# Conditioning vectors: cross-partition sum moved from selector matmuls to vector transpose, reduce and one small matmul

A Trainium2 kernel in Tile, reviewed for correctness before it was run.

## The reference

~~~python
import jax, jax.numpy as jnp
from jax import lax
import numpy as np
D_MODEL = 1024
BATCH = 1
SEQ = 512
DEPTH = 1
DEC_BATCH = 1
DEC_SEQ = 32
PAST_LEN = 512
CHUNK = 64
D_MIX = D_MODEL
RET_WIDTH = D_MIX // 2
RET_HEADS = 4
RET_DK = RET_WIDTH // RET_HEADS
RET_DV = RET_WIDTH // RET_HEADS
RET_ROPE_BASE = 10000.0
ATT_WIDTH = D_MIX - RET_WIDTH
ATT_HEADS = 8
ATT_DH = ATT_WIDTH // ATT_HEADS
ATT_ROT = ATT_DH // 4
IDX_HEADS = 8
IDX_DH = 64
IDX_ROT = IDX_DH // 4
TOPK_MAX = 256
ROPE_THETA = 500000.0
Q_BLOCK = 128
D_FF = 2816
LN_EPS = 1e-5
ALPHA = (2.0 * DEPTH) ** 0.25
BETA = (8.0 * DEPTH) ** -0.25
NEG = -1e30
IN_SIZES = (RET_WIDTH, RET_WIDTH, RET_HEADS * RET_DV, RET_HEADS * RET_DV,
            ATT_WIDTH, ATT_WIDTH, ATT_WIDTH, IDX_HEADS * IDX_DH, IDX_DH, IDX_HEADS)
IN_BETA = (1.0, 1.0, BETA, 1.0, 1.0, 1.0, BETA, 1.0, 1.0, 1.0)
D_IN = sum(IN_SIZES)
kernel_name = "hybrid_retention_dsa_streaming_encoder_step"
F32 = jnp.float32
def layer_norm(x, g, b):
    xf = x.astype(F32)
    mu = jnp.mean(xf, -1, keepdims=True)
    var = jnp.mean(jnp.square(xf - mu), -1, keepdims=True)
    return ((xf - mu) * lax.rsqrt(var + LN_EPS)).astype(x.dtype) * g + b
def head_norm(x):
    xf = x.astype(F32)
    mu = jnp.mean(xf, -1, keepdims=True)
    var = jnp.mean(jnp.square(xf - mu), -1, keepdims=True)
    return (xf - mu) * lax.rsqrt(var + LN_EPS)
def rope_angles(pos, rot_dim, base):
    inv = 1.0 / (base ** (jnp.arange(0, rot_dim, 2, dtype=F32) / rot_dim))
    ang = pos.astype(F32)[:, None] * inv[None, :]
    return jnp.cos(ang), jnp.sin(ang)
def apply_rope(x, cos, sin):
    r = 2 * cos.shape[-1]
    if x.ndim == 4:
        cos, sin = cos[:, None, :], sin[:, None, :]
    xf = x.astype(F32)
    x1, x2, xp = xf[..., : r // 2], xf[..., r // 2: r], xf[..., r:]
    return jnp.concatenate([x1 * cos - x2 * sin, x2 * cos + x1 * sin, xp], -1).astype(x.dtype)
def modulate(x, shift, scale):
    return x * (1.0 + scale[:, None, :]) + shift[:, None, :]
def post_norm(x, out, gate, weight, g, b):
    return layer_norm(ALPHA * x + weight * gate[:, None, :] * out, g, b)
def swiglu(h, w_gate, w_up, w_down):
    a = jnp.einsum('btd,df->btf', h, w_gate)
    u = jnp.einsum('btd,df->btf', h, w_up)
    return jnp.einsum('btf,fd->btd', jax.nn.silu(a) * u, w_down)
def mixer_inputs(h, pos, w_in):
    B, T, _ = h.shape
    z = jnp.einsum('btd,de->bte', h, w_in)
    split_points = [int(s) for s in np.cumsum(IN_SIZES)[:-1]]
    rq, rk, rv, rg, aq, ak, av, iq, ik, iw = jnp.split(z, split_points, axis=-1)
    rcos, rsin = rope_angles(pos, RET_DK, RET_ROPE_BASE)
    acos, asin = rope_angles(pos, ATT_ROT, ROPE_THETA)
    icos, isin = rope_angles(pos, IDX_ROT, ROPE_THETA)
    rq = apply_rope(rq.reshape(B, T, RET_HEADS, RET_DK), rcos, rsin)
    rk = apply_rope(rk.reshape(B, T, RET_HEADS, RET_DK), rcos, rsin) * (RET_DK ** -0.5)
    rv = rv.reshape(B, T, RET_HEADS, RET_DV)
    rg = rg.reshape(B, T, RET_HEADS, RET_DV)
    aq = apply_rope(aq.reshape(B, T, ATT_HEADS, ATT_DH), acos, asin)
    ak = apply_rope(ak.reshape(B, T, ATT_HEADS, ATT_DH), acos, asin)
    av = av.reshape(B, T, ATT_HEADS, ATT_DH)
    iq = apply_rope(iq.reshape(B, T, IDX_HEADS, IDX_DH), icos, isin)
    ik = apply_rope(ik, icos, isin)
    iw = iw * (IDX_HEADS ** -0.5)
    return rq, rk, rv, rg, aq, ak, av, iq, ik, iw
def retention_log_decay():
    return jnp.log(1.0 - 2.0 ** (-5.0 - jnp.arange(RET_HEADS, dtype=F32)))
def retention_chunk(S, q, k, v):
    lg = retention_log_decay()
    C = q.shape[1]
    n = jnp.arange(C, dtype=F32)
    rel = n[:, None] - n[None, :]
    D = jnp.where(rel[None] >= 0, jnp.exp(lg[:, None, None] * jnp.maximum(rel, 0.0)[None]), 0.0)
    qf, kf, vf = q.astype(F32), k.astype(F32), v.astype(F32)
    scores = jnp.einsum('bnhd,bmhd->bhnm', qf, kf) * D[None]
    inner = jnp.einsum('bhnm,bmhe->bnhe', scores, vf)
    cross = jnp.einsum('bnhd,bhde->bnhe', qf, S) * jnp.exp(lg[None, :] * (n[:, None] + 1.0))[None, :, :, None]
    decay_k = jnp.exp(lg[None, :] * (C - 1.0 - n)[:, None])
    S_new = jnp.exp(lg * C)[None, :, None, None] * S + jnp.einsum('bmhd,mh,bmhe->bhde', kf, decay_k, vf)
    return S_new, inner + cross
def retention_prompt(q, k, v):
    B, T, H, dk = q.shape
    nc = T // CHUNK
    def to_chunks(a):
        return a.reshape(B, nc, CHUNK, *a.shape[2:]).swapaxes(0, 1)
    S0 = jnp.zeros((B, H, dk, RET_DV), F32)
    S, o = lax.scan(lambda s, qkv: retention_chunk(s, *qkv), S0, (to_chunks(q), to_chunks(k), to_chunks(v)))
    return S, o.swapaxes(0, 1).reshape(B, T, H, RET_DV)
def dsa_attend(q, iq, iw, qpos, k, v, ik, topk):
    L = k.shape[1]
    s = jnp.einsum('bqhd,bsd->bqhs', iq.astype(F32), ik.astype(F32)) * (IDX_DH ** -0.5)
    index_score = jnp.einsum('bqh,bqhs->bqs', iw.astype(F32), jax.nn.relu(s))
    limit = (qpos // CHUNK + 1) * CHUNK
    admissible = jnp.arange(L, dtype=jnp.int32)[None, :] < limit[:, None]
    index_score = jnp.where(admissible[None], index_score, NEG)
    _, idx = lax.top_k(index_score, topk)
    valid = idx < limit[None, :, None]
    kg = jax.vmap(lambda kk, ii: kk[ii])(k, idx)
    vg = jax.vmap(lambda vv, ii: vv[ii])(v, idx)
    logits = jnp.einsum('bqhd,bqkhd->bqhk', q.astype(F32), kg.astype(F32)) * (ATT_DH ** -0.5)
    logits = jnp.where(valid[:, :, None, :], logits, NEG)
    p = jax.nn.softmax(logits, axis=-1)
    return jnp.einsum('bqhk,bqkhd->bqhd', p, vg.astype(F32)).astype(q.dtype)
def dsa_prompt(q, k, v, iq, ik, iw):
    B, T = q.shape[:2]
    nb = T // Q_BLOCK
    topk = min(TOPK_MAX, T // 4)
    def blocks(a):
        return a.reshape(B, nb, Q_BLOCK, *a.shape[2:]).swapaxes(0, 1)
    qpos = jnp.arange(T, dtype=jnp.int32).reshape(nb, Q_BLOCK)
    o = lax.map(lambda a: dsa_attend(a[0], a[1], a[2], a[3], k, v, ik, topk),
                (blocks(q), blocks(iq), blocks(iw), qpos))
    return o.swapaxes(0, 1).reshape(B, T, ATT_HEADS, ATT_DH)
def encoder_layer(x, c, w_cond, b_cond, f1_gate, f1_up, f1_down, ln1_g, ln1_b, w_in, w_out, ln2_g, ln2_b,
                  f2_gate, f2_up, f2_down, ln3_g, ln3_b, past):
    B, T, _ = x.shape
    mod = jnp.einsum('bd,de->be', jax.nn.silu(c), w_cond) + b_cond
    sh1, sc1, gt1, sh2, sc2, gt2, sh3, sc3, gt3 = jnp.split(mod, 9, axis=-1)
    x = post_norm(x, swiglu(modulate(x, sh1, sc1), f1_gate, f1_up, f1_down), 1.0 + gt1, 0.5, ln1_g, ln1_b)
    h = modulate(x, sh2, sc2)
    if past is None:
        pos = jnp.arange(T, dtype=jnp.int32)
    else:
        past_k, past_v, past_ik, ret_s0 = past
        pos = past_k.shape[1] + jnp.arange(T, dtype=jnp.int32)
    rq, rk, rv, rg, aq, ak, av, iq, ik, iw = mixer_inputs(h, pos, w_in)
    if past is None:
        ret_s, o_ret = retention_prompt(rq, rk, rv)
        o_att = dsa_prompt(aq, ak, av, iq, ik, iw)
    else:
        ret_s, o_ret = retention_chunk(ret_s0.astype(F32), rq, rk, rv)
        k_all = jnp.concatenate([past_k, ak], axis=1)
        v_all = jnp.concatenate([past_v, av], axis=1)
        ik_all = jnp.concatenate([past_ik, ik], axis=1)
        L = k_all.shape[1]
        o_att = dsa_attend(aq, iq, iw, pos, k_all, v_all, ik_all, min(TOPK_MAX, L // 4))
    o_ret = (head_norm(o_ret) * jax.nn.silu(rg.astype(F32))).astype(x.dtype).reshape(B, T, RET_WIDTH)
    mixed = jnp.concatenate([o_ret, o_att.reshape(B, T, ATT_WIDTH)], axis=-1)
    x = post_norm(x, jnp.einsum('btm,md->btd', mixed, w_out), 1.0 + gt2, 1.0, ln2_g, ln2_b)
    x = post_norm(x, swiglu(modulate(x, sh3, sc3), f2_gate, f2_up, f2_down), 1.0 + gt3, 0.5, ln3_g, ln3_b)
    return x, (ak, av, ik, ret_s.astype(x.dtype))
def setup_inputs(seed: int = 0) -> dict:
    key = jax.random.key(seed)
    ks = jax.random.split(key, 32)
    nrm = jax.random.normal
    d_in_scale = jnp.asarray(np.concatenate([np.full((s,), b, np.float32) for s, b in zip(IN_SIZES, IN_BETA)]))
    return {
        'x_prompt': nrm(ks[0], (BATCH, SEQ, D_MODEL), F32),
        'x_sample': nrm(ks[1], (DEC_BATCH, DEC_SEQ, D_MODEL), F32),
        'c_prompt': nrm(ks[2], (BATCH, D_MODEL), F32),
        'c_sample': nrm(ks[3], (DEC_BATCH, D_MODEL), F32),
        'cache_k': nrm(ks[4], (DEPTH, DEC_BATCH, PAST_LEN, ATT_HEADS, ATT_DH), F32),
        'cache_v': nrm(ks[5], (DEPTH, DEC_BATCH, PAST_LEN, ATT_HEADS, ATT_DH), F32),
        'cache_idx_k': nrm(ks[6], (DEPTH, DEC_BATCH, PAST_LEN, IDX_DH), F32),
        'state_ret': nrm(ks[7], (DEPTH, DEC_BATCH, RET_HEADS, RET_DK, RET_DV), F32),
        'w_cond': nrm(ks[8], (DEPTH, D_MODEL, 9 * D_MODEL), F32) * (0.1 * D_MODEL ** -0.5),
        'b_cond': nrm(ks[9], (DEPTH, 9 * D_MODEL), F32) * 0.01,
        'ffn1_w_gate': nrm(ks[10], (DEPTH, D_MODEL, D_FF), F32) * D_MODEL ** -0.5,
        'ffn1_w_up': nrm(ks[11], (DEPTH, D_MODEL, D_FF), F32) * D_MODEL ** -0.5,
        'ffn1_w_down': nrm(ks[12], (DEPTH, D_FF, D_MODEL), F32) * (BETA * D_FF ** -0.5),
        'ln1_g': 1.0 + 0.02 * nrm(ks[13], (DEPTH, D_MODEL), F32),
        'ln1_b': 0.02 * nrm(ks[14], (DEPTH, D_MODEL), F32),
        'w_in': nrm(ks[15], (DEPTH, D_MODEL, D_IN), F32) * (D_MODEL ** -0.5) * d_in_scale,
        'w_out': nrm(ks[16], (DEPTH, D_MIX, D_MODEL), F32) * (BETA * D_MIX ** -0.5),
        'ln2_g': 1.0 + 0.02 * nrm(ks[17], (DEPTH, D_MODEL), F32),
        'ln2_b': 0.02 * nrm(ks[18], (DEPTH, D_MODEL), F32),
        'ffn2_w_gate': nrm(ks[19], (DEPTH, D_MODEL, D_FF), F32) * D_MODEL ** -0.5,
        'ffn2_w_up': nrm(ks[20], (DEPTH, D_MODEL, D_FF), F32) * D_MODEL ** -0.5,
        'ffn2_w_down': nrm(ks[21], (DEPTH, D_FF, D_MODEL), F32) * (BETA * D_FF ** -0.5),
        'ln3_g': 1.0 + 0.02 * nrm(ks[22], (DEPTH, D_MODEL), F32),
        'ln3_b': 0.02 * nrm(ks[23], (DEPTH, D_MODEL), F32),
    }
def reference(x_prompt, x_sample, c_prompt, c_sample, cache_k, cache_v, cache_idx_k, state_ret,
              w_cond, b_cond, ffn1_w_gate, ffn1_w_up, ffn1_w_down, ln1_g, ln1_b, w_in, w_out, ln2_g, ln2_b,
              ffn2_w_gate, ffn2_w_up, ffn2_w_down, ln3_g, ln3_b):
    y_prompt, y_sample = x_prompt, x_sample
    st_p, st_s = [], []
    for l in range(DEPTH):
        params = (w_cond[l], b_cond[l], ffn1_w_gate[l], ffn1_w_up[l], ffn1_w_down[l], ln1_g[l], ln1_b[l],
                  w_in[l], w_out[l], ln2_g[l], ln2_b[l], ffn2_w_gate[l], ffn2_w_up[l], ffn2_w_down[l],
                  ln3_g[l], ln3_b[l])
        y_prompt, sp = encoder_layer(y_prompt, c_prompt, *params, past=None)
        y_sample, ss = encoder_layer(y_sample, c_sample, *params,
                                     past=(cache_k[l], cache_v[l], cache_idx_k[l], state_ret[l]))
        st_p.append(sp)
        st_s.append(ss)
    new_k_prompt = jnp.stack([s[0] for s in st_p])
    new_v_prompt = jnp.stack([s[1] for s in st_p])
    new_idx_k_prompt = jnp.stack([s[2] for s in st_p])
    state_ret_prompt = jnp.stack([s[3] for s in st_p])
    new_k_sample = jnp.stack([s[0] for s in st_s])
    new_v_sample = jnp.stack([s[1] for s in st_s])
    new_idx_k_sample = jnp.stack([s[2] for s in st_s])
    state_ret_sample = jnp.stack([s[3] for s in st_s])
    return (y_prompt, y_sample, new_k_prompt, new_v_prompt, new_idx_k_prompt, state_ret_prompt,
            new_k_sample, new_v_sample, new_idx_k_sample, state_ret_sample)
_drawn_inputs = setup_inputs
def setup_inputs(seed=0):
    import zlib
    import numpy as np
    out = dict(_drawn_inputs(seed))
    spreads = {}
    factors = {'ln2_g': 2.846, 'ln2_b': 2.875, 'ln3_g': 2.819, 'ln3_b': 2.91}
    for name, (base, spread) in spreads.items():
        noise = np.random.default_rng([zlib.crc32(name.encode()), seed]).standard_normal(out[name].shape)
        drawn = base * np.exp(spread * noise) if base else spread * noise
        out[name] = __import__('jax').numpy.asarray(drawn.astype(out[name].dtype))
    for name, factor in factors.items():
        out[name] = (out[name] * factor).astype(out[name].dtype)
    return out
~~~

## The kernel before

This version passed the check below.

Parts that the change does not touch are left out, as marked.

~~~python
import math
from contextlib import ExitStack
import numpy as np
import concourse.bass as bass
import concourse.tile as tile
from concourse import mybir
from concourse._compat import with_exitstack
F32 = mybir.dt.float32
FR = mybir.dt.float32r
I32 = mybir.dt.int32
AF = mybir.ActivationFunctionType
ALU = mybir.AluOpType
NOSYNC = mybir.DependencyInfo(mybir.DependencyClass.NoSync, mybir.DependencyReason.DATA)
P = 128
D = 1024
ND = D // P
TP = 512
TS = 32
T = TP + TS
HT = T // 2
FF = 2816
NF = FF // P
ALPHA = 2.0 ** 0.25
EPS = 1e-5
NEG = -1e30
MARK = -3.4e38
GAM = [1.0 - 2.0 ** (-5.0 - h) for h in range(4)]
HALVES = ((0, HT), (HT, T))
SEGS = ((((0, HT), 0),), (((HT, TP), 0), ((TP, T), 1)))
DOWN_G = ((0, 8), (8, 15), (15, 22))
AHEAD = 3
@with_exitstack
def encoder_layer_kernel(ctx, tc, xT, cT, wc1, w_cond, b_condT, lnp, w_gu1, w_dn1, w_in, w_out, w_gu2, w_dn2,
                         ckT, cv, cikT, s0, cmat, ropes, dec, csm,
                         yT, akT, avT, ikT, st_p, st_s):
    nc = tc.nc
    ctx.enter_context(nc.allow_low_precision("operands are split exactly into two float32r parts"))
    const = ctx.enter_context(tc.tile_pool(name="const", bufs=1))
    up = ctx.enter_context(tc.tile_pool(name="up", bufs=35))
    wr = ctx.enter_context(tc.tile_pool(name="wr", bufs=3))
    wh = ctx.enter_context(tc.tile_pool(name="wh", bufs=5))
    sp = ctx.enter_context(tc.tile_pool(name="sp", bufs=4))
    sm = ctx.enter_context(tc.tile_pool(name="sm", bufs=4))
    pp = ctx.enter_context(tc.tile_pool(name="pp", bufs=4, space=bass.MemoryType.PSUM))
    def unit(name, dt=F32):
        return up.tile([P, 2, T], dt, name=name, tag="u")
    def scr(name, shape=None, dt=F32):
        return sp.tile(shape or [P, T], dt, name=name, tag="s", bufs=4)
    def half_scr(name, shape=None):
        return sp.tile(shape or [P, HT], F32, name=name, tag="t", bufs=4)
    def bank(tag, name):
        return pp.tile([P, 512], F32, name=name, tag=tag, bufs=dict(a=3, l=2, t=2, o=1)[tag])
    last = {}
    def ordered(kind, r):
        if kind in last:
            tc.add_manual_dep(r.ins, last[kind], NOSYNC, reason="order of issue")
        last[kind] = r.ins.name
    def load(*a):
        ordered("load", nc.sync.dma_start(*a))
    def mm(*a, **kw):
        ordered("pe", nc.tensor.matmul(*a, **kw))
    def turned(*a):
        ordered("pe", nc.tensor.transpose(*a))
    jobs = []
    flags = set()
    now = [0]
    def resume(job, base):
        n = next(job, None)
        if n is not None:
            jobs.append((base + n, job))
    def spawn(job):
        resume(job, now[0] + 1)
    def tick():
        now[0] += 1
        due = [j for t, j in jobs if t <= now[0]]
        jobs[:] = [x for x in jobs if x[0] > now[0]]
        for job in due:
            resume(job, now[0])
    c_sb = const.tile([P, ND, 2], F32, name="c_sb")
    load(c_sb, cT)
    cm = const.tile([P, 2 * P + 32], F32, name="cm")
    ident, ones, e0 = cm[:, 0:P], cm[:, P:2 * P], cm[:, 2 * P:]
    bc = const.tile([P, 72], F32, name="bc")
    modT = const.tile([P, 2, 72], F32, name="modT")
    lp = const.tile([P, 6, ND], F32, name="lp")
    cz = const.tile([P, ND, 32], F32, name="cz")
    nc.vector.memset(cz, 0.0)
    ct = const.tile([P, ND, 2], F32, name="ct")
    nc.scalar.activation(ct, c_sb, AF.Tanh, scale=0.5)
    nc.vector.tensor_scalar(ct, ct, 0.5, 0.5, op0=ALU.mult, op1=ALU.add)
    nc.vector.tensor_mul(cz[:, :, 0:2], ct, c_sb)
    def mod(r, m):
        return modT[:, r, 8 * m:8 * m + 8]
    def fetch_w(src, n, name):
        raw = wr.tile([P, ND, P], F32, name=f"wr_{name}", tag="wr")
        load(raw[:, :n, :], src)
        return raw
    def split_w(raw, n, name, lo_eng=None, pool=None, pin=False, src=None):
        if pool is None:
            hl = wh.tile([P, 2, ND, P], FR, name=f"wh_{name}", tag="wh")
            hi, lo = hl[:, 0], hl[:, 1]
        else:
            hi, lo = (pool.tile([P, ND, P], FR, name=f"wu_{name}", tag="u") for _ in range(2))
        c = nc.scalar.copy(hi[:, :n, :], raw[:, :n, :])
        if pin:
            tc.keep_in_program_order(c)
        if src is not None and lo_eng is None:
            nc.scalar.mul(lo[:, :n, :], hi[:, :n, :].bitcast(F32), -1.0)
            nc.gpsimd.dma_start(lo[:, :n, :], src, accum_op=ALU.add)
        else:
            (lo_eng or nc.gpsimd).tensor_tensor(lo[:, :n, :], raw[:, :n, :], hi[:, :n, :].bitcast(F32), op=ALU.subtract)
        return hi, lo
    def mm3(ps, hl, k, act, a, b, start, stop):
        hi, lo = hl
        mm(ps, hi[:, k, :], act[:, 0, a:b], start=start, stop=False)
        mm(ps, hi[:, k, :], act[:, 1, a:b], start=False, stop=False)
        mm(ps, lo[:, k, :], act[:, 0, a:b], start=False, stop=stop)
    stream = []
    split = []
    def ensure(n):
# ... lines 121 to 165 left out
    def proj_residual(act, xr, coef, order, finish, need=(), ahead={}):
        last = order[-1][2] - 1
        hls, banks, left = {}, {}, {}
        Q = scr("Q", [P, 2, HT])
        S = scr("S", [P, 2, HT])
        def shift(i):
# ... lines 172 to 176 left out
            pr = sp.tile([P, HT], FR, name="shr", tag="t", bufs=4)
            nc.scalar.copy(pr, Si)
            yield 2
            pc = bank("t", "shp")
            mm(pc[:, :HT], onesr, pr, start=True, stop=True)
            c = half_scr("shc")
            nc.scalar.copy(c, pc[:, :HT])
            cb = c.unsqueeze(1).to_broadcast([P, 2, HT])
            for j in range(4):
                nc.vector.tensor_tensor(xr[j][:, :, a:b], xr[j][:, :, a:b], cb, op=ALU.subtract)
# ... lines 187 to 237 left out
    def ln_half(xr, S, Q, i):
        a, b = HALVES[i]
        pm = bank("t", "pm")
        mm(pm[:, :HT], ones, S[:, i], start=True, stop=True)
        pv = bank("t", "pv")
        mm(pv[:, :HT], ones, Q[:, i], start=True, stop=True)
        z = half_scr("lnz")
        y = sp.tile([P, HT], F32, name="lny", tag="rs", bufs=2)
# ... lines 246 to 248 left out
        def centre(j, mean=m):
            x = xr[j][:, :, a:b]
            nc.vector.tensor_tensor(x, x, mean[:, :HT].unsqueeze(1).to_broadcast([P, 2, HT]), op=ALU.subtract)
        q = 0.375 + 35.0 / 128.0 * 9e-4
        v = pv[:, :HT]
# ... lines 254 to 289 left out
    def residual_next(xr, rs, al, j):
        for i, (a, b) in enumerate(HALVES):
            rb = rs[i].unsqueeze(1).to_broadcast([P, 2, HT])
            tc.keep_in_program_order(nc.gpsimd.tensor_tensor(xr[j][:, :, a:b], xr[j][:, :, a:b], rb, op=ALU.mult))
        for d in (2 * j, 2 * j + 1):
            tc.keep_in_program_order(nc.scalar.activation(xv(xr, d), xv(xr, d), AF.Identity, bias=al[1][:, d:d + 1],
                                                          scale=al[0][:, d:d + 1]))
    def small(name):
        return const.tile([P, ND], F32, name=name)
    def mod_consts(n, msh, msc, lg, lb):
        G, B = [], []
# ... lines 301 to 321 left out
    DN = [(d, *g, i) for d in range(6) for g in DOWN_G for i in range(2)]
    DN += [(6, 0, 8, 0), (6, 0, 8, 1), (6, 8, 15, 0), (6, 15, 22, 0)] + [(7, *g, 0) for g in DOWN_G]
    DN += [(6, *g, 1) for g in ((8, 12), (12, 15), (15, 18), (18, 22))] + [(7, *g, 1) for g in DOWN_G]
    OUT = [(d, 0, 8, i) for i in range(2) for d in range(ND)]
# ... lines 326 to 333 left out
    for c in range(4):
        queue_w(w_in[c], lo_eng=nc.gpsimd if c else nc.vector, pool=up)
    for c in [4] + [17 + hh + 4 * j for hh in range(4) for j in range(3)] + [
            5 + c + 4 * j for c in range(4) for j in range(3)] + [29, 30, 31, 32]:
        queue_w(w_in[c])
    for d in range(ND):
        queue_w(w_out[d], lo_eng=nc.vector if d % 2 else None, pool=up if d > 3 else None)
    for which in range(2):
        queue_w(w_gu2[0, which], pool=up)
    queue_w(w_gu2[1, 0])
    queue_w(w_gu2[1, 1], pool=up)
    queue_ffn(w_gu2, w_dn2, 2)
    xr = [unit(f"xr{j}") for j in range(4)]
    h = new_h("h1_")
    g1 = const.tile([P, 2, ND], F32, name="g1")
    sts = [([None, None], {}) for _ in range(2)]
    ACC = ((0, 0, 0, "a"), (0, 0, 1, "a"), (0, 1, 0, "a"), (0, 1, 1, "o"), (1, 0, 0, "t"), (1, 0, 1, "t"), (1, 1, 0, "l"))
# ... lines 351 to 362 left out
    for d in range(ND):
        for q in range(2):
            wcs.append(up.tile([P, 4, 256], F32, name="wc1", tag="u"))
            load(wcs[-1], wc1[d, q])
        if d == 0:
            load(cm, cmat)
            load(bc, b_condT)
            load(lp, lnp)
        if d % 2 == 0:
# ... lines 372 to 374 left out
    def pinned(r):
        tc.keep_in_program_order(r)
    def c1_part(pc, d, q):
        w = wcs[2 * d + q]
        for k in range(4):
            for e in range(2):
                j = 2 * (k % 2) + e
                mm(pc[32 * j:32 * j + 32, 0:P], cz[:, 4 * q + k, :], w[:, k, P * e:P * e + P],
                   start=(q == 0 and k < 2), stop=(q == 1 and k > 1), tile_position=(0, 32 * j), skip_group_check=True)
    zeros = unit("zeros")
    nc.gpsimd.memset(zeros[:, 0, 0:256], 0.0)
    idle = bank("l", "idle")
    def spin(n):
        for _ in range(n):
            mm(idle[:, 0:256], zeros[:, 0, 0:P], zeros[:, 0, 0:256], start=True, stop=True)
    spin(4)
    c1b = bank("l", "c1")
    for d in range(ND):
        if d in (1, 2, 3):
            spin((4, 2, 6)[d - 1])
        pc = c1b[:, 2 * P * (d % 2):2 * P * (d % 2) + 2 * P]
        c1_part(pc, d, 0)
        c1_part(pc, d, 1)
        me = half_scr("me", [P, P])
        pinned(nc.scalar.copy(me, pc[:, 0:P]))
        if d in (0, 1, 2, 7):
            n = min(d, 3)
            sts[n // 2][0][n % 2] = split_w(raws[n], ND, "gu_e", nc.vector if n in (1, 2) else None,
                                            up if n < 2 else None, True)
        for n in range(2, len(ACC)):
            catch_up(n, d - (n // 2 if n < 6 else 8))
        turned(pc[:, P:2 * P], me, ident)
        v = pc[:, P:2 * P].rearrange("p (k e z) -> p k e z", k=2, z=32)
        m = modT[:, :, 0:16].rearrange("p r (e x) -> p e r x", e=2)[:, :, :, d]
        bb = bc[:, 0:16].rearrange("p (e x) -> p e x", e=2)[:, :, d:d + 1].to_broadcast([P, 2, 2])
        nc.vector.tensor_tensor(m, v[:, 0, :, 0:2], bb, op=ALU.add)
        nc.vector.tensor_tensor(m, v[:, 1, :, 0:2], m, op=ALU.add)
        nc.vector.tensor_scalar(g1[:, :, d:d + 1], modT[:, :, 8 + d:9 + d], 1.0, None, op0=ALU.add)
        x = xv(xr, d)
        for i in range(2):
            a0, b0 = HALVES[i]
            f = half_scr("hf")
            for (a, b), r in SEGS[i]:
                nc.vector.tensor_scalar(f[:, a - a0:b - a0], x[:, a:b], g1[:, r, d:d + 1], modT[:, r, d:d + 1],
                                        op0=ALU.mult, op1=ALU.add)
            pinned(nc.scalar.copy(h[d][:, 0, a0:b0], f))
            nc.vector.tensor_tensor(h[d][:, 1, a0:b0], f, h[d][:, 0, a0:b0].bitcast(F32), op=ALU.subtract)
        for n in range(2):
            catch_up(n, d)
    for top in (ND - 1, ND):
        for n in range(len(ACC)):
            catch_up(n, top)
    ensure(AHEAD)
    onesr = const.tile([P, P], FR, name="onesr")
    nc.vector.tensor_scalar(onesr, ones, 2.0, None, op0=ALU.mult)
    def cond_done(m, acc):
        yield 4
        pc = bank("o", "cc")
        for r in range(2):
            w = acc[r].rearrange("p (d g x) -> p g d x", g=4, x=32)
            for g in range(4):
                mm(pc[32 * g:32 * g + 32, 256 * r:256 * r + 256], e0, w[:, g], start=True, stop=True,
                   tile_position=(0, 32 * g), skip_group_check=True)
        me = scr("mec", [P, 512])
        nc.vector.transpose(me, pc)
        nc.vector.tensor_tensor(modT[:, :, 8 * m:8 * m + 8], me.rearrange("p (r d z) -> p r d z", r=2, z=32)[:, :, :, 0],
                                bc[:, 8 * m:8 * m + 8].unsqueeze(1).to_broadcast([P, 2, 8]), op=ALU.add)
        flags.add(("mod", m))
    def cond(*parts):
        n = 0
        for m, pace in parts:
            acc = [up.tile([P, 1024], F32, name=f"ca{m}_{r}", tag="u") for r in range(2)]
            for d in range(ND):
                w = up.tile([P, 1024], F32, name=f"wc{m}_{d}", tag="u")
                load(w, w_cond[d * P:(d + 1) * P, 1024 * m:1024 * m + 1024])
                for r in range(2):
                    c = cz[:, d, r:r + 1]
                    if d == 0:
                        nc.vector.tensor_scalar(acc[r], w, c, None, op0=ALU.mult)
                    else:
                        nc.vector.scalar_tensor_tensor(acc[r], w, c, acc[r], op0=ALU.mult, op1=ALU.add)
                n += 1
                yield pace[n % len(pace)]
            spawn(cond_done(m, acc))
    def known(*ms):
        assert all(("mod", m) in flags for m in ms), ms
    hid = []
    for f in range(NF):
        hid.append(unit("hid", FR))
        if f < 2:
            if f == 1:
                ffn_mm(sts[1], h, 1, 1)
            for i in range(2):
                ffn_act(sts[f], hid[f], i)
        else:
            ffn_up(h, hid[f])
        if f == 1:
            for j in range(4):
                nc.gpsimd.tensor_scalar(xr[j], xr[j], ALPHA, 0.0, op0=ALU.mult, op1=ALU.add)
            spawn(cond(*((m, (2, 2, 2, 3)) for m in (2, 3, 4, 5))))
    known(2, 3, 4, 5)
    spawn(cond((6, (2, 2, 3)), (7, (2, 2, 3))))
    C1 = gate_coef(1, 2, 0.25)
    al1 = alpha_ln(1, lp[:, 0, :], lp[:, 1, :])
    al2 = alpha_ln(2, lp[:, 2, :], lp[:, 3, :])
# ... lines 480 to 485 left out
    xd = nc.dram_tensor("x_spill", [4, P, 2 * T], F32, kind="Internal").ap()
# ... lines 487 to 494 left out
    SWAP = [q_ ^ 8 for q_ in range(32)]
# ... lines 496 to 499 left out
    ROT = slice(48, 80)
    def rope_gather(rp, slot, z):
        nc.sync.dma_start(rp[32 * slot:32 * slot + 32, 0, :], z[ROT])
    def rope_turn(rp, *zs):
        r = rp[0:32 * len(zs)]
        nc.vector.stream_shuffle(r[:, 1, :], r[:, 0, :], SWAP)
        nc.vector.tensor_mul(r, r, tabA[0:32 * len(zs)])
        nc.vector.tensor_add(r[:, 0, :], r[:, 0, :], r[:, 1, :])
        for slot, z in enumerate(zs):
            nc.sync.dma_start(z[ROT], rp[32 * slot:32 * slot + 32, 0, :])
    def project_full(out):
        sw = scr("sw")
        def evac(ps, a, b):
            nc.scalar.copy(sw[0:64, a:b], ps[64:128])
            nc.scalar.copy(sw[64:128, a:b], ps[0:64])
            last["evac"] = nc.vector.tensor_mul(out[:, a:b], ps, tabR[:, 0, a:b]).ins.name
        project(evac)
        nc.gpsimd.tensor_mul(sw, sw, tabR[:, 1, :])
        nc.gpsimd.tensor_add(out, out, sw)
    def own(s):
        return slice(64 * s, 64 * s + 64)
    def parts(dst, src):
        nc.scalar.copy(dst[:, 0, 0:TP], src[:, 0:TP])
        r = nc.vector.tensor_tensor(dst[:, 1, 0:TP], src[:, 0:TP], dst[:, 0, 0:TP].bitcast(F32), op=ALU.subtract)
        return behind(r, "evac")
    def behind(r, kind):
        if kind in last:
            tc.add_manual_dep(r.ins, last[kind], NOSYNC, reason="pace")
        return r
    def pair_products(places, items):
        for i, (q, k, t) in enumerate(items):
            L = P * (t + 1)
            for n, (e, f) in enumerate(((0, 0), (0, 1), (1, 0))):
                for s in range(2):
                    mm(places[s][i][:, :L], q[own(s), e, t * P:(t + 1) * P], k[own(s), f, 0:L], start=(n == 0),
                       stop=(n == 2), skip_group_check=True)
    hls = [next_w(0) for c in range(4)]
    misc = unit("misc")
    cs = misc[:, 0, 0:276]
    load(cs, csm)
    gk = cs[:, 0:16]
    gks = cs[:, 16:20]
    gq = cs[:, 20:148]
    sel = cs[:, 148:276]
    iqz = misc[:, 0, 288:544]
    nc.gpsimd.memset(iqz, 0.0)
    cik = misc[:, 1, 0:512]
    load(cik, cikT)
    tabA, tabR = unit("tabA"), unit("tabR")
    load(tabA, ropes[0])
    load(tabR, ropes[1])
    ix, ix2 = unit("ix"), unit("ix2")
    ikd = ix[:, 0, :]
    z = ikd
    iqf = [unit("iqf") for _ in range(2)]
    qs = [iqf[c // 2][:, c % 2, :] for c in range(4)]
    for i, (a, b) in enumerate(HALVES):
        accs = [(hls[c], bank(("aaao", "lltt")[i][c], "in")[:, :HT]) for c in range(4)]
        k_outer(accs, h, i)
        for c, (_, ps) in enumerate(accs):
            taken((z, *qs)[c])(ps, a, b)
    rp = unit("rp")
    ikk = ix2[:, 0, :]
    for g in range(2):
        nc.sync.dma_start(rp[16 * g:16 * g + 16, 0, :], z[48:64])
    for c in range(3):
        rope_gather(rp, 1 + c, qs[c])
    for g in range(2):
        nc.sync.dma_start(ikk[80 * g:80 * g + 48], z[0:48])
    rope_turn(rp, ikk, *qs[:3])
    iw = ix[:, 1, 0:32].rearrange("p (t f) -> p t f", t=4)
    iws = ix[:, 1, 32:34]
    ikn = ikk[:, TP:T]
    ISC = (8.0 ** -0.5) * (64.0 ** -0.5)
    nc.sync.dma_start(ikT, ikk[0:64, :])
    iks = unit("iks", FR)
    def head_weights():
        yield 0
        piw = bank("t", "piw")
        zw, id64 = z[64:128], ident[64:128, 64:128]
        for t in range(4):
            turned(piw[:, 64 * t:64 * t + 64], zw[:, t * P:(t + 1) * P], id64)
# ... lines 582 to 615 left out
    def indexer():
# ... lines 617 to 620 left out
        for t in range(1, 4):
            L = P * (t + 1)
            acc = work[t]
            n = 512 // L
            for c in range(0, 4, n):
# ... lines 626 to 628 left out
                for s in range(2):
                    rl = scr("rl")
                    nc.scalar.activation(rl[:, :n * L], pair[s][:, :n * L], AF.Relu)
                    for e in range(n):
                        hh = 2 * (c + e) + s
                        r, f = rl[:, L * e:L * e + L], iw[:, t, hh:hh + 1]
                        if hh == 0:
                            nc.vector.tensor_scalar(acc, r, f, None, op0=ALU.mult)
                        else:
                            nc.vector.scalar_tensor_tensor(acc, r, f, acc, op0=ALU.mult, op1=ALU.add)
                yield 1
            nc.vector.memset(acc[0:64, L - 64:L], NEG)
            flags.add(("score", t))
            if t == 1:
                spawn(topk())
        psA, psB = bank("a", "iss"), bank("o", "iss2")
        for g in range(2):
            ps, p2 = bank("l", "isg"), bank("l", "isg2")
            lq = iqz[:, 128 * g:128 * g + 128]
            mm(ps, lq, cik, start=True, stop=True)
            mm(p2[:, 0:32], lq, ikn, start=True, stop=True)
            rl = scr("rls")
            nc.vector.tensor_scalar(rl[:, 0:512], ps, 0.0, iws[:, g:g + 1], op0=ALU.max, op1=ALU.mult)
            nc.vector.tensor_scalar(rl[:, 512:544], p2[:, 0:32], 0.0, iws[:, g:g + 1], op0=ALU.max, op1=ALU.mult)
            yield 1
            mm(psA, sel, rl[:, 0:512], start=(g == 0), stop=(g == 1))
            mm(psB[:, 0:32], sel, rl[:, 512:544], start=(g == 0), stop=(g == 1))
        nc.scalar.copy(work['s'][:, 0:512], psA)
        nc.scalar.copy(work['s'][:, 512:544], psB[:, 0:32])
        flags.add(("score", 's'))
    def topk():
        for t, rate in ((1, 2), (2, 2), (3, 2), ('s', 1)):
# ... lines 661 to 663 left out
            for n in range(17 if t == 's' else 16):
                m8 = sm.tile([P, 8], F32, name="m8", tag="m8")
# ... lines 666 to 670 left out
            if t != 's':
                L = P * (t + 1)
# ... lines 673 to 681 left out
    def value_chunk(V, vsm, out, flag):
        z = scr("vz")
        def evac(ps, a, b):
            nc.scalar.copy(z[:, a:b], ps)
        def turn():
            yield 1
            pt = bank("t", "vt")
            for t in range(4):
                turned(pt[:, t * P:(t + 1) * P], z[:, t * P:(t + 1) * P], ident)
            nc.scalar.copy(V, pt)
            pt = bank("t", "vts")
            turned(pt[0:32, 0:P], z[:, TP:T], ident)
            nc.vector.tensor_copy(vsm, pt[0:32, 0:P])
            yield 1
# ... lines 696 to 704 left out
    def retention(hh):
# ... lines 706 to 723 left out
        V = vu[:, 0, 0:512]
# ... lines 725 to 728 left out
        def side():
            yield 1
            for mt in range(4):
# ... lines 732 to 734 left out
                ps = bank("l", "rs")
                mm(ps[:, :n], k[:, mt * P:(mt + 1) * P], q[:, mt * P:TP], start=True, stop=True)
                nc.vector.tensor_mul(sT[mt], ps[:, :n], Dh[:, :n])
            pk = bank("t", "rkt")
            for mt in range(3):
                turned(pk[:, mt * P:(mt + 1) * P], k[:, mt * P:(mt + 1) * P], ident)
            for mt in range(3):
                nc.scalar.activation(kt[:, mt * P:(mt + 1) * P], pk[:, mt * P:(mt + 1) * P], AF.Copy,
                                     scale=gk[:, 4 * hh + mt:4 * hh + mt + 1])
            yield 1
            pz = bank("l", "rz")
            mm(pz[0:32, 0:32], k[:, TP:T], q[:, TP:T], start=True, stop=True)
            nc.vector.tensor_mul(ss[0:32], pz[0:32, 0:32], Dh[0:32, 0:32])
            yield from wait_for(("V", hh))
            po = bank("a", "ro")
            for nt in range(4):
                for mt in range(nt + 1):
                    mm(po[:, nt * P:(nt + 1) * P], sT[mt][:, (nt - mt) * P:(nt - mt + 1) * P],
                       V[:, mt * P:(mt + 1) * P], start=(mt == 0), stop=(mt == nt))
            po2 = bank("l", "ro2")
            mm(po2[0:32, 0:P], ss[0:32], vsm, start=True, stop=False)
            mm(po2[0:32, 0:P], qs, S0, start=False, stop=True)
            nc.scalar.copy(on, po)
            nc.scalar.copy(on2[0:32], po2[0:32, 0:P])
# ... lines 759 to 761 left out
            pk = bank("t", "rkt2")
            turned(pk[:, 0:P], k[:, 3 * P:TP], ident)
            turned(pk[0:32, P:2 * P], k[:, TP:T], ident)
            nc.scalar.activation(kt3, pk[:, 0:P], AF.Copy, scale=gk[:, 4 * hh + 3:4 * hh + 4])
            nc.scalar.activation(ks[0:32], pk[0:32, P:2 * P], AF.Copy, scale=gks[0:32, hh:hh + 1])
            yield 1
            pst = bank("l", "rst")
            for mt in range(4):
                mm(pst[:, 0:P], kt[:, mt * P:(mt + 1) * P] if mt < 3 else kt3,
                   V[:, mt * P:(mt + 1) * P], start=(mt == 0), stop=(mt == 3))
            ps2 = pst[:, P:2 * P]
            mm(ps2, ks[0:32], vsm, start=True, stop=True, skip_group_check=True)
            nc.scalar.copy(so, pst[:, 0:P])
            nc.sync.dma_start(st_p[hh], so)
            nc.vector.scalar_tensor_tensor(so2, S0, GAM[hh] ** 32, ps2, op0=ALU.mult, op1=ALU.add)
            nc.sync.dma_start(st_s[hh], so2)
            yield 1
            for j, (x, rows) in enumerate(normed):
                nc.scalar.activation(x, x, AF.Identity, bias=w[:rows, 2, j:j + 1], scale=w[:rows, 1, j:j + 1])
            yield 1
            pt = bank("t", "rot")
            for nt in range(4):
                turned(pt[:, nt * P:(nt + 1) * P], on[:, nt * P:(nt + 1) * P], ident)
            nc.scalar.activation(rt[:, 0:TP], pt, AF.Copy, scale=0.5)
            pt2 = bank("a", "rot2")
            turned(pt2[:, 0:32], on2[0:32], ident[0:32, 0:32])
            nc.scalar.activation(rt[:, TP:T], pt2[:, 0:32], AF.Copy, scale=0.5)
            flags.add(("ret", hh))
        spawn(side())
        value_chunk(V, vsm, None, ("V", hh))
    def head_norm(parts):
        n = len(parts)
        stt = sm.tile([P, n, 6], F32, name="bst", tag="bst")
        mv = sm.tile([P, n, 2], F32, name="bmv", tag="bmv")
        w = sm.tile([P, 3, n], F32, name="hnw", tag="hnw")
        nc.gpsimd.memset(mv[:, n - 1, :], 0.0)
        for j, (x, rows) in enumerate(parts):
            nc.vector.bn_stats(stt[:rows, j, :], x)
            nc.vector.bn_aggr(mv[:rows, j, :], stt[:rows, j, :])
        v, y, z = w[:, 0], w[:, 1], w[:, 2]
        nc.vector.tensor_scalar(v, mv[:, :, 1], EPS, None, op0=ALU.add)
# ... lines 803 to 809 left out
    def softmax_rows(Pt, mx):
        nm = sm.tile([P, 1], F32, name="nm", tag="nm")
        nc.vector.tensor_scalar(nm, mx, -0.125, None, op0=ALU.mult)
        l = sm.tile([P, 1], F32, name="l", tag="l")
        nc.scalar.activation(Pt, Pt, AF.Exp, bias=nm, scale=0.125, accum_out=l)
        rl = sm.tile([P, 1], F32, name="rl", tag="rl")
# ... lines 816 to 821 left out
    def pair_inputs(c):
# ... lines 823 to 825 left out
        V = unit("aV")
# ... lines 827 to 853 left out
    def sample_attention(g):
# ... lines 855 to 857 left out
        cvt = up.tile([P, 4, 256], F32, name="cvt", tag="u")
# ... lines 859 to 861 left out
        for j in range(4):
            c = 2 * g + j // 2
            lq = Vs[c][:, 1, 32 * (j % 2):32 * (j % 2) + 32]
            mm(ps[32 * j:32 * j + 32, :], lq, ck[:, j // 2, 0:512], start=True, stop=True, tile_position=(0, 32 * j),
               skip_group_check=True)
            mm(p2[32 * j:32 * j + 32, 0:32], lq, Vs[c][:, 1, 64:96], start=True, stop=True,
               tile_position=(0, 32 * j), skip_group_check=True)
        pu = unit("Psu")
        Pt = pu[:, 0, :]
        mx = sm.tile([P, 2], F32, name="mx2", tag="mx2")
        masked(Pt[:, 0:512], ps, work['s'][:, 0:512], mx[:, 0:1])
        masked(Pt[:, 512:544], p2[:, 0:32], work['s'][:, 512:544], mx[:, 1:2])
        m = sm.tile([P, 1], F32, name="mxs", tag="mx")
# ... lines 875 to 878 left out
        for t in range(4):
            turned(pt[:, t * P:(t + 1) * P], Pt[:, t * P:(t + 1) * P], ident)
        turned(pt2[0:32, 0:P], Pt[:, 512:544], ident)
        PT = pu[:, 1, 0:512]
        nc.scalar.copy(PT, pt)
# ... lines 884 to 888 left out
        for e in range(2):
            for t in range(4):
                for j in (2 * e, 2 * e + 1):
                    mm(pcs[j], cvt[:, t, 64 * j:64 * j + 64], PT[:, t * P + 32 * j:t * P + 32 * j + 32],
                       start=(t == 0), stop=False, skip_group_check=True)
            for j in (2 * e, 2 * e + 1):
                mm(pcs[j], Vs[2 * g + e][0:32, 1, 128 + 64 * (j % 2):192 + 64 * (j % 2)],
                   PT2[0:32, 32 * j:32 * j + 32], start=False, stop=True, skip_group_check=True)
        for e in range(2):
            mixed_part(4 + 2 * g + e, po[:, 32 * e:32 * e + 32], TP, T)
        flags.add(("sample", g))
    def attention():
        GROUPS = (((0, 0, P), (1, P, 3 * P)), ((2, 0, 3 * P),), ((3, 0, TP),))
# ... lines 902 to 904 left out
        def logits(c, n):
# ... lines 906 to 910 left out
            for t, a, b in GROUPS[n]:
                for s, ps in enumerate(pair):
                    Pt = pus[c, n, s][:, 0, a:b]
                    mx = sm.tile([P, 1], F32, name="mx", tag="mx")
                    masked(Pt, ps[:, a:b], work[t], mx)
                    softmax_rows(Pt, mx)
        def turn(c, n):
            L = GROUPS[n][-1][2]
            for s in range(2):
                pu = pus[c, n, s]
                pt = bank("t", "pt")
                for a in range(0, L, P):
                    turned(pt[:, a:a + P], pu[:, 0, a:a + P], ident)
                nc.scalar.copy(pu[:, 1, :L], pt[:, :L])
        def values(c, n):
# ... lines 926 to 929 left out
            for t, a, b in GROUPS[n]:
                for kt in range(t + 1):
                    for s in range(2):
                        mm(po[own(s), t * P:(t + 1) * P], V[:, kt * P + 64 * s:kt * P + 64 * s + 64],
                           pus[c, n, s][:, 1, a + kt * P:a + kt * P + P], start=(kt == 0), stop=(kt == t),
                           skip_group_check=True)
            if n == 1:
                mixed_part(4 + c, po[:, 0:3 * P], 0, 3 * P)
# ... lines 938 to 1014 left out
    def finish_out(i, S, Q):
# ... lines 1016 to 1018 left out
        y, centre = ln_half(xr, S, Q, i)
        yb = y.unsqueeze(1).to_broadcast([P, 2, HT])
        xs = [xr[j][:, :, a:b] for j in range(4)]
        for j in range(4):
            if j:
                centre(j)
            nc.vector.tensor_tensor(xs[j], xs[j], yb, op=ALU.mult)
        for d in range(ND):
            x = xs[d // 2][:, d % 2]
            g, bb = lp[:, 4, d:d + 1], lp[:, 5, d:d + 1]
            if d in ((5, 7), (3, 5, 7))[i]:
                r = nc.vector.tensor_scalar(x, x, g, bb, op0=ALU.mult, op1=ALU.add)
            else:
                r = nc.scalar.activation(x, x, AF.Identity, bias=bb, scale=g)
            tc.keep_in_program_order(r)
            if d < 2:
                nc.sync.dma_start(yT[d][:, a:b], x)
            elif d % 2:
                nc.sync.dma_start(yT[d - 1:d + 1].rearrange("d p t -> p d t")[:, :, a:b], xs[d // 2])
    proj_residual(hid, xr, C3, DN, finish_out)
    while jobs:
        tick()
_OUTS = [((ND, P, T), "float32"), ((4, P, T), "float32"), ((4, P, T), "float32"), ((64, T), "float32"),
         ((4, P, P), "float32"), ((4, P, P), "float32")]
def _rope_tables():
    f = np.float32
    pos = np.arange(T, dtype=f)
    out = np.zeros((2, P, 2, T), f)
    def cs(rot, base):
        inv = (f(1.0) / (f(base) ** (np.arange(0, rot, 2, dtype=f) / f(rot)))).astype(f)
        ang = pos[:, None] * inv[None, :]
        return np.cos(ang).T, np.sin(ang).T
    c, s = cs(16, 500000.0)
    out[0, :, 0, :] = 1.0
    for r0 in range(0, P, 16):
        out[0, r0:r0 + 8, 0], out[0, r0 + 8:r0 + 16, 0] = c, c
        out[0, r0:r0 + 8, 1], out[0, r0 + 8:r0 + 16, 1] = -s, s
    c, s = cs(128, 10000.0)
    out[1, 0:64, 0], out[1, 64:128, 0] = c, c
    out[1, 0:64, 1], out[1, 64:128, 1] = -s, s
    return out
def _consts():
    m = np.arange(P)
    cmat = np.zeros((P, 2 * P + 32), np.float32)
    cmat[:, 0:P] = np.eye(P)
    cmat[:, P:2 * P] = 1.0 / D
    cmat[:, 2 * P] = 1.0
    g = np.array(GAM, np.float64)
    rel = np.arange(512)[None, :] - m[:, None]
    dec = np.where(rel[None] >= 0, g[:, None, None] ** np.maximum(rel, 0)[None], 0.0) * 128.0 ** -0.5
    csm = np.zeros((P, 276), np.float64)
    csm[:, 148:] = (m[:, None] % 32 == m[None, :] % 32)
    for h in range(4):
        for t in range(4):
            csm[:, 4 * h + t] = g[h] ** (511 - (t * P + m)) * 128.0 ** -0.5
        csm[:32, 16 + h] = g[h] ** (31 - m[:32]) * 128.0 ** -0.5
        csm[:, 20 + 32 * h:52 + 32 * h] = g[h] ** (np.arange(32)[None, :] + 1)
    return cmat, dec.astype(np.float32), csm.astype(np.float32)
def _pair_rows():
    r = np.arange
    return np.concatenate([r(16, 64), r(0, 16), r(64, 128)])
def _in_columns():
    r = np.arange
    ik, iw = r(4096, 4160), r(4160, 4168)
    cols = [np.concatenate([ik[_pair_rows()[:64]], iw, ik[:56]])]
    for base in (3584, 2560, 2048, 3072, 0, 512, 1024, 1536):
        rows = _pair_rows() if base in (3584, 2560, 2048) else r(P)
        cols += [base + P * c + rows for c in range(4)]
    return cols
def kernel(x_prompt, x_sample, c_prompt, c_sample, cache_k, cache_v, cache_idx_k, state_ret,
           w_cond, b_cond, ffn1_w_gate, ffn1_w_up, ffn1_w_down, ln1_g, ln1_b, w_in, w_out, ln2_g, ln2_b,
           ffn2_w_gate, ffn2_w_up, ffn2_w_down, ln3_g, ln3_b):
    import concourse.bacc as _bacc
    from concourse.bass_utils import run_bass_kernel_spmd as _run
    A = np.asarray
    rows = _pair_rows()
    cmat, dec, csm = _consts()
    def blocks(w):
        w = A(w)
        k, n = w.shape[0] // P, w.shape[1] // P
        return w.reshape(k, P, n, P).transpose(2, 1, 0, 3)
    def gate_up(g, u):
        return np.stack([blocks(g[0]), blocks(u[0])], axis=1)
    win, wc = A(w_in)[0], A(w_cond)[0]
    ins = {
        "xT": np.concatenate([A(x_prompt)[0], A(x_sample)[0]], 0).T.reshape(ND, P, T),
        "cT": np.stack([A(c_prompt)[0].reshape(ND, P).T, A(c_sample)[0].reshape(ND, P).T], -1),
        "wc1": wc[:, :2 * D].reshape(2, 4, P, 2, ND, P).transpose(4, 0, 2, 1, 3, 5).reshape(ND, 2, P, 4, 256),
        "w_cond": wc,
        "b_condT": A(b_cond)[0].reshape(72, P).T,
        "lnp": np.stack([A(v)[0].reshape(ND, P).T for v in (ln1_g, ln1_b, ln2_g, ln2_b, ln3_g, ln3_b)], 1),
        "w_gu1": gate_up(A(ffn1_w_gate), A(ffn1_w_up)),
        "w_dn1": blocks(A(ffn1_w_down)[0]),
        "w_in": np.stack([win[:, c].reshape(ND, P, P).transpose(1, 0, 2) for c in _in_columns()]),
        "w_out": blocks(A(w_out)[0]),
        "w_gu2": gate_up(A(ffn2_w_gate), A(ffn2_w_up)),
        "w_dn2": blocks(A(ffn2_w_down)[0]),
        "ckT": A(cache_k)[0, 0].reshape(512, 512).T.reshape(4, P, 512)[:, rows],
        "cv": A(cache_v)[0, 0].reshape(4, P, 2, 256).transpose(2, 1, 0, 3),
        "cikT": np.concatenate([A(cache_idx_k)[0, 0].T] * 2, 0)[rows],
        "s0": A(state_ret)[0, 0],
        "cmat": cmat, "ropes": _rope_tables(), "dec": dec, "csm": csm,
    }
    nc = _bacc.Bacc("TRN2", target_bir_lowering=False, num_devices=1, dynamic_dma_scratch_size=1024)
    arrays, args = {}, []
    for name, a in ins.items():
        a = np.ascontiguousarray(a)
        arrays[f"in_{name}"] = a
        args.append(nc.dram_tensor(f"in_{name}", a.shape, mybir.dt.from_np(a.dtype), kind="ExternalInput").ap())
    for i, (shape, dtype) in enumerate(_OUTS):
        args.append(nc.dram_tensor(f"out_{i}", shape, mybir.dt.from_np(np.dtype(dtype)), kind="ExternalOutput").ap())
# ... lines 1130 to 1133 left out
    y = yT.reshape(D, T).T
    back = np.argsort(rows)
    k = akT[:, back].reshape(512, T).T.reshape(1, 1, T, 8, 64)
    v = avT.reshape(512, T).T.reshape(1, 1, T, 8, 64)
    ik = ikT[back[:64]].T.reshape(1, 1, T, 64)
    c = np.ascontiguousarray
    return (c(y[:TP][None]), c(y[TP:][None]), c(k[:, :, :TP]), c(v[:, :, :TP]), c(ik[:, :, :TP]),
            c(sp_[None, None]), c(k[:, :, TP:]), c(v[:, :, TP:]), c(ik[:, :, TP:]), c(ss_[None, None]))
~~~

## The change

Each conditioning part leaves two [128, 1024] accumulators whose partitions must be summed and laid out as columns of `modT`. The old tail used eight fp32 matmuls with 256 moving columns and a transpose out of PSUM. The new tail transposes 32x32 blocks and reduces them on the vector engine, then adds the four partition groups with one 64-column matmul against a selector, so the tensor engine does far less work. The selector already used by the sample indexer moves into the constant tile `cm`, so both users share it.

~~~diff
--- before.py
+++ after.py
@@ -77,10 +77,10 @@
         for job in due:
             resume(job, now[0])
     c_sb = const.tile([P, ND, 2], F32, name="c_sb")
     load(c_sb, cT)
-    cm = const.tile([P, 2 * P + 32], F32, name="cm")
-    ident, ones, e0 = cm[:, 0:P], cm[:, P:2 * P], cm[:, 2 * P:]
+    cm = const.tile([P, 3 * P], F32, name="cm")
+    ident, ones, sel = cm[:, 0:P], cm[:, P:2 * P], cm[:, 2 * P:]
     bc = const.tile([P, 72], F32, name="bc")
     modT = const.tile([P, 2, 72], F32, name="modT")
     lp = const.tile([P, 6, ND], F32, name="lp")
     cz = const.tile([P, ND, 32], F32, name="cz")
@@ -427,19 +427,24 @@
     ensure(AHEAD)
     onesr = const.tile([P, P], FR, name="onesr")
     nc.vector.tensor_scalar(onesr, ones, 2.0, None, op0=ALU.mult)
     def cond_done(m, acc):
-        yield 4
+        red = sm.tile([P, 2, 32], F32, name="red", tag="red", bufs=2)
+        tr = up.tile([P, 1024], F32, name="ctr", tag="u")
+        for r in range(2):
+            yield 1
+            nc.vector.transpose(tr, acc[r])
+            yield 1
+            nc.vector.tensor_reduce(red[:, r, :], tr.rearrange("p (j k) -> p j k", k=32), axis=mybir.AxisListType.X,
+                                    op=ALU.add)
+        yield 2
         pc = bank("o", "cc")
-        for r in range(2):
-            w = acc[r].rearrange("p (d g x) -> p g d x", g=4, x=32)
-            for g in range(4):
-                mm(pc[32 * g:32 * g + 32, 256 * r:256 * r + 256], e0, w[:, g], start=True, stop=True,
-                   tile_position=(0, 32 * g), skip_group_check=True)
-        me = scr("mec", [P, 512])
-        nc.vector.transpose(me, pc)
-        nc.vector.tensor_tensor(modT[:, :, 8 * m:8 * m + 8], me.rearrange("p (r d z) -> p r d z", r=2, z=32)[:, :, :, 0],
-                                bc[:, 8 * m:8 * m + 8].unsqueeze(1).to_broadcast([P, 2, 8]), op=ALU.add)
+        mm(pc[:, 0:64], sel, red.rearrange("p r j -> p (r j)"), start=True, stop=True)
+        v = pc[:, 0:64].rearrange("p (r d g) -> p g r d", r=2, g=4)
+        for g in range(4):
+            rows = slice(32 * g, 32 * g + 32)
+            nc.vector.tensor_tensor(modT[rows, :, 8 * m:8 * m + 8], v[rows, g],
+                                    bc[rows, 8 * m:8 * m + 8].unsqueeze(1).to_broadcast([32, 2, 8]), op=ALU.add)
         flags.add(("mod", m))
     def cond(*parts):
         n = 0
         for m, pace in parts:
@@ -534,14 +539,13 @@
                     mm(places[s][i][:, :L], q[own(s), e, t * P:(t + 1) * P], k[own(s), f, 0:L], start=(n == 0),
                        stop=(n == 2), skip_group_check=True)
     hls = [next_w(0) for c in range(4)]
     misc = unit("misc")
-    cs = misc[:, 0, 0:276]
+    cs = misc[:, 0, 0:148]
     load(cs, csm)
     gk = cs[:, 0:16]
     gks = cs[:, 16:20]
     gq = cs[:, 20:148]
-    sel = cs[:, 148:276]
     iqz = misc[:, 0, 288:544]
     nc.gpsimd.memset(iqz, 0.0)
     cik = misc[:, 1, 0:512]
     load(cik, cikT)
@@ -1058,17 +1062,16 @@
     out[1, 0:64, 1], out[1, 64:128, 1] = -s, s
     return out
 def _consts():
     m = np.arange(P)
-    cmat = np.zeros((P, 2 * P + 32), np.float32)
+    cmat = np.zeros((P, 3 * P), np.float32)
     cmat[:, 0:P] = np.eye(P)
     cmat[:, P:2 * P] = 1.0 / D
-    cmat[:, 2 * P] = 1.0
+    cmat[:, 2 * P:] = (m[:, None] % 32 == m[None, :] % 32)
     g = np.array(GAM, np.float64)
     rel = np.arange(512)[None, :] - m[:, None]
     dec = np.where(rel[None] >= 0, g[:, None, None] ** np.maximum(rel, 0)[None], 0.0) * 128.0 ** -0.5
-    csm = np.zeros((P, 276), np.float64)
-    csm[:, 148:] = (m[:, None] % 32 == m[None, :] % 32)
+    csm = np.zeros((P, 148), np.float64)
     for h in range(4):
         for t in range(4):
             csm[:, 4 * h + t] = g[h] ** (511 - (t * P + m)) * 128.0 ** -0.5
         csm[:32, 16 + h] = g[h] ** (31 - m[:32]) * 128.0 ** -0.5
~~~

## The check

The check is the build for the chip, then a run in the instruction-level simulator with its race detector on. The run must end, and the outputs must be finite and agree with the reference within bounds. The ways it can end:

A. it passes
B. a data race: two accesses to the same memory (SBUF, PSUM or DRAM) that nothing orders, a PSUM bank conflict among them
C. a semaphore race: a wait that different increments can meet, or an increment or clear that is not ordered with a wait and can change what the wait sees
D. deadlock or hang: instructions wait on each other for ever, whether the build finds the cycle, the simulator stops, or the run times out
E. NaN or inf turns up in an output or on the way
F. wrong values: finite, but they differ from the reference by more than the check allows
G. a read of memory that was never written or still holds another tile's data, or an access out of bounds
H. the build refuses the kernel: no space, an operand or instruction that the hardware rules do not allow, or a check of the builder such as low-precision accumulation
I. the chip stops the program with an error

## The review, before the run

**Index algebra.** The old code already relied on `nc.vector.transpose` turning each 32x32 block in place.
- After it, `tr[32G+x, 32j+k] = acc[32G+k, 32j+x]`.
- The reduce over `k` gives `red[32G+x, r, j]`, a sum over one group of 32 partitions.
- `sel[p, m]` is 1 where `p % 32 == m % 32`, so `pc[32g+x, 32r+j]` is the full sum for column `32j+x`.
- `modT[32g+x, r, 8m+d]` needs column `128d+32g+x`, that is `j = 4d+g`. `"p (r d g) -> p g r d"` with `v[rows, g]` picks `32r+4d+g`. This is correct.

**Operands.** The four adds start at partitions 0, 32, 64 and 96. PSUM input, `bc` and `modT` share a quadrant. Only one input is in PSUM, within the limit of the Trainium skill's PSUM page. The 64 output columns fit one bank.

**Uninitialised reads.** Both halves of `red` are written before the matmul. The matmul has `start=True` on all 128 partitions of `pc[:, 0:64]`, and only those columns are read. `cmat` is [128, 384], as `cm` is. `csm` and `cs` both shrink to 148, and `gk`, `gks` and `gq` lie below 148.

**Selector.** `sel` now comes from `cm`, loaded long before the indexer, with the same contents. No shown line still uses `e0`.

**Ordering.** `tr` is reused for r = 1. That write after the r = 0 reduce is a tracked hazard within one tile. `red` has two buffers and is separate for each part. `pc` takes the single "o" bank only at the matmul, and the adds free it. There are no hand-written semaphores.

**Build-time pacing.** `known(2, 3, 4, 5)` asserts after the `hid` loop.
- The pace (2,2,2,3) over 32 loads sums to 72, so the last `cond_done` is spawned at tick 73 after the start.
- The old flag came at 73+1+4 = 78. The new yields sum to 6, so it comes at 80.
- `ffn_up` is not shown. One tick per gate/up half over f = 2..21 gives 4 x 20 = 80 ticks, and a job due at 80 runs on that tick. It fits with no slack.
- Parts 6 and 7 finish at 45 instead of 43, against 50 entries in `DN`.

**Slots of tag "u" (35).** This deserves the least trust. `tr` is a new tile of that tag.
- The steady load is `xr` 4, `h` 8 and `hid` up to 22, which makes 34.
- At tick 75, in f = 20, the first transpose needs `acc[0]`, `acc[1]` and `tr`.
- If `hid[20]` is first written after the third product of that f, as the order of `ACC` suggests, the count is 12+20+3 = 35.
- `acc[0]` is then free, and `hid[20]` makes 35 again. `acc[1]` goes at tick 77 and `tr` at 78, before `hid[21]`.
- If `hid[20]` came one tick earlier, the count would be 36. The last products of f = 21 could still run and release `h`, provided the conditioning matmul does not stand before them in the PE order.
- Between parts the peak stays at 5: two old accumulators, two new ones, and either `tr` or a weight tile.
- In the down projection, 26 plus weights plus 3 stays below 35. Part 8 is scheduled in lines not shown.

**Space.** `cm` grows by 384 bytes per partition and `red` adds 512.
- Known tiles before: 152,320 + 12,288 + 40,960 + 15,232 + about 3,936 = 224,736.
- The SBUF page gives 224 KiB per partition. Less a scratch of 1,024, that is 228,352.
- About 3,600 bytes remained for the small tiles, which look like 2,000 to 2,400. The extra 896 fits, narrowly.

**Numerics.** The sums stay fp32 with a different order, so rounding differs by about 1e-7. That could flip a top-k tie only by bad luck.

Chances: A 68%, B 1%, C 1%, D 13%, E 0.5%, F 3%, G 1%, H 12%, I 0.5%.

Forecast: A

## The result

The version deadlocked.

~~~text
DeadlockException: Deadlock detected!
Tile wu_w_4576 (needed by I-4578, InstTensorTensor from kernel.py::111) is waiting for a slot of tag 'u' of pool 'up' (bufs=35); all of that tag's slots are held by ca7_0_3947, ca7_1_3948, hid_1081, hid_1210, hid_1347, hid_1484, hid_1623, hid_1756, hid_1885, hid_2024, hid_2165, hid_2298, hid_2427, hid_2564, hid_2701, hid_2840, hid_2973, hid_3102, hid_3231, hid_625, hid_638, hid_686, hid_815, hid_948, wu_w_4557, wu_w_4558, wu_w_4563, wu_w_4564, wu_w_4569, wu_w_4570, wu_w_4575, xr0_88, xr1_89, xr2_90, xr3_91.
If the tiles on a line above must be live at the same time, raise bufs= for their tag or give some of them another tag.
  line 1133, in kernel: with tile.TileContext(nc) as tc:
~~~

## The repair

A later version passed the same check. Against the failing version:

~~~diff
--- before.py
+++ after.py
@@ -423,26 +423,26 @@
             catch_up(n, d)
     for top in (ND - 1, ND):
         for n in range(len(ACC)):
             catch_up(n, top)
     ensure(AHEAD)
     onesr = const.tile([P, P], FR, name="onesr")
     nc.vector.tensor_scalar(onesr, ones, 2.0, None, op0=ALU.mult)
     def cond_done(m, acc):
         red = sm.tile([P, 2, 32], F32, name="red", tag="red", bufs=2)
-        tr = up.tile([P, 1024], F32, name="ctr", tag="u")
         for r in range(2):
-            yield 1
-            nc.vector.transpose(tr, acc[r])
-            yield 1
-            nc.vector.tensor_reduce(red[:, r, :], tr.rearrange("p (j k) -> p j k", k=32), axis=mybir.AxisListType.X,
-                                    op=ALU.add)
-        yield 2
+            for j in range(2):
+                yield 1
+                tr = scr("ctr", [P, 512])
+                nc.vector.transpose(tr, acc[r][:, 512 * j:512 * j + 512])
+                nc.vector.tensor_reduce(red[:, r, 16 * j:16 * j + 16], tr.rearrange("p (j k) -> p j k", k=32),
+                                        axis=mybir.AxisListType.X, op=ALU.add)
+        yield 1
         pc = bank("o", "cc")
         mm(pc[:, 0:64], sel, red.rearrange("p r j -> p (r j)"), start=True, stop=True)
         v = pc[:, 0:64].rearrange("p (r d g) -> p g r d", r=2, g=4)
         for g in range(4):
             rows = slice(32 * g, 32 * g + 32)
             nc.vector.tensor_tensor(modT[rows, :, 8 * m:8 * m + 8], v[rows, g],
                                     bc[rows, 8 * m:8 * m + 8].unsqueeze(1).to_broadcast([32, 2, 8]), op=ALU.add)
         flags.add(("mod", m))
     def cond(*parts):
~~~

## Why

The fault is one line of the new `cond_done`: `tr = up.tile([P, 1024], F32, name="ctr", tag="u")`. It makes the release of the accumulators depend on a free slot of the very tag that the accumulators fill.

**The 35 holders.**
- Four `xr`.
- All 22 `hid` tiles of the first FFN, which the down projection reads until its `d = 7` entries.
- `ca7_0` and `ca7_1`, the accumulators of conditioning part 7.
- Seven `wu_w` tiles.

The `wu_w` tiles come from `queue_w(w_in[c], lo_eng=nc.gpsimd if c else nc.vector, pool=up)`. Each `split_w` with a pool takes two `u` tiles, so four weights need eight. `wu_w_4576` is the eighth, the `lo` tile of the fourth weight. I-4578 is the subtract that first writes it. The demand is 22 + 4 + 8 + 2 = 36 against 35.

**Order in the code.**
- `ca7_0` is still held, so its last reader, `nc.vector.transpose(tr, acc[r])` for r = 0, has not run. That transpose is also the first write of part 7's `tr`, and no `ctr` tile is among the holders.
- Tiles of one tag are first written in code order. So I-4578 stands before the transpose in the code.
- The waiter is therefore the earlier `wu_w_4576`. It needs a slot that `ca7_0` would free. `ca7_0` is freed by a later transpose, whose `tr` stands behind `wu_w_4576` for a slot of the same tag.

**Why nothing else frees a slot.** The in-projection needs the seven weight tiles and stands behind the waiter. The `hid` tiles need the last down products. `mm` chains all matmuls in issue order. If the conditioning matmul stands before those products, it blocks them, because it waits for `red` and so for `tr`. By the yields it comes 45 ticks after the spawn, and `DN` has 50 entries, which fits one tick per entry. The lines that call `tick()` are left out, so this link is inferred.

**Why the version before passed.** Its tail first read the accumulators at tick 43, against tick 40 now, and the change does not touch the weight queue. So the 36th tile most likely had to wait there too. But the `e0` matmuls read `acc` directly into PSUM and needed no `u` slot. They could run, free the accumulators and end the wait.

**The repair.** `tr = scr("ctr", [P, 512])` takes the scratch from pool `sp`, tag `s`. Releasing `ca7_0` no longer needs a `u` slot, so `wu_w_4576` can wait and then go on. This removes the cycle. It does not hide it: the demand of 36 is unchanged and only the circular part is gone. The loop over `j` and the slices `512 * j` and `16 * j` follow from the smaller scratch, since a tile of tag `s` holds `T` = 544 columns. The yields now bring the matmul at tick 44 instead of 45. No run shows whether that matters. `sel`, `red`, the single matmul and the four adds are unchanged in the passing version, so none of them had to be mended.

The tool's advice to raise `bufs=` would need at least 37 slots, not 36. With 36, `wu_w_4576` gets its slot and `tr` still finds none (not run).

## On a chip

Nothing reaches a chip: the message is raised while the kernel is built, at `with tile.TileContext(nc) as tc:`, so there is no program to run. This rests on the tool message; it is a fault of slot allocation and not of any hardware rule.

## The review in hindsight

The review named the right area, "Slots of tag "u" (35)", and then closed it with "In the down projection, 26 plus weights plus 3 stays below 35." The word "weights" was never given a number. `for c in range(4): queue_w(w_in[c], ..., pool=up)` and the two `pool.tile` calls in `split_w` make it eight. 26 + 8 + 3 is 37, and even with only the two accumulators it is 36.

The careful counting went to f = 20 and 21 of the up projection, which did not fail. There the review wrote down the mechanism that matters, "provided the conditioning matmul does not stand before them in the PE order", but did not carry it to the down projection. Its own figures of 45 ticks and 50 entries put that matmul before the last products, if each entry takes one tick. The lines that place the `w_in` splits among the entries are left out, so the order could be suspected but not proved.

For the down projection it also treated `tr` only as one more tile in a sum. It did not ask there whether the step that frees `acc` must itself obtain a slot of tag `u`. The line `tr = up.tile(...)` shows that it must.

The checks of index algebra, operands and the selector stand, since the repair kept the layout of `red`, left the matmul, the adds and the selector as they were, and passed.

## What to carry to other kernels

When a change adds a scratch tile, ask which tiles its use will free, and do not take the scratch from the tag of the tiles it must free without counting a slot for it at every phase. Demand beyond a tag's slots may still build when the releasing step can run while the waiter waits, so check everything that step waits for; a scratch of the same tag can turn that wait into a deadlock. Count a shared tag at every phase with a number for each user, prefetched weights queued for the next phase included. Before raising `bufs=`, count the waiter and also the tile that stands behind it.
